# A change to a kernel

A Trainium2 kernel in raw Bass. Each change is traced through the code before it is run; then its result is given, and at the end why.

## The inputs

From the reference program:

~~~python
D_MODEL = 1024
BATCH = 1
SEQ = 256
DEPTH = 2
N_MIXERS = 2
Q_BLOCK = 128
ROPE_THETA = 10000.0
NORM_EPS = 1e-6
DIFF_HEAD_DIM = 64
DIFF_HEADS = D_MODEL // (2 * DIFF_HEAD_DIM)
DIFF_QK_WIDTH = DIFF_HEADS * 2 * DIFF_HEAD_DIM
DIFF_V_DIM = 2 * DIFF_HEAD_DIM
DIFF_V_WIDTH = DIFF_HEADS * DIFF_V_DIM
MLA_NOPE = 128
MLA_ROPE = 64
MLA_QK_DIM = MLA_NOPE + MLA_ROPE
MLA_V = 128
MLA_HEADS = D_MODEL // MLA_V
MLA_Q_LORA = 3 * D_MODEL // 8
MLA_KV_LORA = D_MODEL // 4
MLA_A_WIDTH = MLA_Q_LORA + MLA_KV_LORA + MLA_ROPE
N_GROUPS = 8
EXPERTS_PER_GROUP = 8
N_EXPERTS = N_GROUPS * EXPERTS_PER_GROUP
TOP_K = 2
EXPERT_FF = D_MODEL // 4
DEPTH_2 = 1
HEAD_DIM = 64
N_HEADS_SWA = D_MODEL // (2 * HEAD_DIM)
N_KV_SWA = max(1, N_HEADS_SWA // 4)
N_HEADS_FOX = D_MODEL // (2 * HEAD_DIM)
WINDOW = 128
BLOCK = 128
D_FF = ((8 * D_MODEL // 3 + 127) // 128) * 128
CONV_WIDTH = 3
EPS = 1e-6
NEG = -1e30
Q_A = N_HEADS_SWA * HEAD_DIM
KV_A = N_KV_SWA * HEAD_DIM
F_B = N_HEADS_FOX
def setup_inputs(seed=0):
    out = dict(first_inputs(seed))
    for name, value in second_inputs(seed + 1).items():
        if name != "x":
            out[name + "_2"] = value
    return out
def setup_inputs(seed=0):
    import zlib
    import numpy as np
    out = dict(_drawn_inputs(seed))
    spreads = {}
    factors = {'diff_lambda_k2': 4.106,
     'mla_q_a_norm': 5.603,
     'mla_kv_a_norm': 2.992,
     'mla_q_norm': 7.694,
     'mla_k_norm': 5.313,
     'moe_b_group': 3.882,
     'moe_b_expert': 3.93,
     'b_ada_2': 3.371,
     'g_attn_2': 7.717,
     'b_f_2': 3.42,
     'sinks_2': 170.309,
     'g_mlp_2': 4.803,
     'conv_b_2': 8.0}
    for name, (base, spread) in spreads.items():
        noise = np.random.default_rng([zlib.crc32(name.encode()), seed]).standard_normal(out[name].shape)
        drawn = base * np.exp(spread * noise) if base else spread * noise
        out[name] = __import__('jax').numpy.asarray(drawn.astype(out[name].dtype))
    for name, factor in factors.items():
        out[name] = (out[name] * factor).astype(out[name].dtype)
    return out
~~~

## The kernel

This version passes the check below. Parts that the changes do not touch are left out, as marked.

~~~python
import math
from contextlib import ExitStack
import numpy as np
import concourse.bass as bass
from concourse import mybir
ALU = mybir.AluOpType
ACT = mybir.ActivationFunctionType
F32 = mybir.dt.float32
I32 = mybir.dt.int32
AX = mybir.AxisListType.X
P = 128
S = 256
# ... lines 13 to 36 left out
HEADS = 8
# ... lines 38 to 75 left out
    before = (np.arange(P)[:, None] < np.arange(P)[None, :]).astype(np.float32)
# ... lines 77 to 81 left out
def build(nc, t, out):
    with ExitStack() as ctx:
# ... lines 84 to 93 left out
        def shared(kind, total):
            if kind not in counted_up:
                counted_up[kind] = [ctx.enter_context(nc.semaphore(kind)), 0]
            signal = Signal(*counted_up[kind])
            counted_up[kind][1] += total
            return signal
        X = sb("X", [P, TT, D])
# ... lines 101 to 103 left out
        A = sb("A", [P, 8192])
# ... lines 105 to 107 left out
        stat = sb("stat", [P, 512])
# ... lines 109 to 113 left out
        ident, ones, before = at["ident"], at["ones"], at["before"]
# ... lines 115 to 148 left out
        dve_step, pool_step = sem("dve_step"), sem("pool_step")
# ... lines 150 to 191 left out
        def norm_stage(tile_ready, gain, shift=None, extra=(), late_root=False):
            st = Stage()
            squares, rooted = shared("norm_squares", TT), shared("norm_rooted", TT)
            scaled = shared("norm_scaled", 0 if late_root else TT)
            turned, out_v, out_a = shared("norm_turned", 2 * TT), shared("norm_out_v", 4 * TT), shared("norm_out_a", 4 * TT)
            ssq, rstd = stat[:, 0:TT], stat[:, 2:2 + TT]
            def square(act, tt):
                tile_ready(act, tt)
                nc.scalar.activation(hn[:, tt, :], X[:, tt, :], ACT.Square,
                                     accum_out=ssq[:, tt:tt + 1]).then_inc(squares.sem, 1)
# ... lines 202 to 295 left out
        class OutStage:
            def __init__(self, blocks, add_to, heads_norm=None, gain=None):
                self.blocks, self.add_to, self.heads_norm, self.gain = blocks, add_to, heads_norm, gain
                self.summed, self.added = shared("block_summed", 2), shared("block_added", 2 * TT)
                self.turned = shared("turn_done", 4)
                self.out_v, self.out_a = shared("turn_out_v", TT), shared("turn_out_a", TT)
# ... lines 302 to 378 left out
            def vector(self, dve, i):
                if self.heads_norm:
                    if i in (HEADS - 2, 2 * HEADS - 2):
                        self.heads_norm(dve, i // HEADS, 0)
                    if i == HEADS + 1:
                        self.heads_norm(dve, 0, 1)
                if i == (HEADS + 2 if self.heads_norm else HEADS):
                    self.evac_heads(dve, 0, 1)
                if i == 2 * HEADS - 1:
                    self.add(dve, 0, 0)
# ... lines 389 to 392 left out
        def project_stage(name, ready, lhs, blocks, evac, fold=None, sbanks=(0, 1, 2, 3), turn_next=None, parted=None,
                          column=None):
            st = Stage()
            copied = shared("product_copied", TT * len(blocks))
# ... lines 397 to 400 left out
            def tensor(pe):
                for n, (w, parts) in enumerate(blocks):
# ... lines 403 to 431 left out
            for n, (w, parts) in enumerate(blocks):
# ... lines 433 to 440 left out
            def drain(eng):
                for n, (w, parts) in enumerate(blocks):
# ... lines 443 to 463 left out
        def turn_stage(name, ready, jobs, scalar_only=False, fill_ready=None, bank0=4):
# ... lines 465 to 467 left out
            turned, out_v, out_a = (shared("turn_done", len(fills)), shared("turn_out_v", by_scalar.count(False)),
                                    shared("turn_out_a", by_scalar.count(True)))
            def left(eng, f):
                (eng.wait_ge(*(out_a if by_scalar[f] else out_v)(by_scalar[0:f + 1].count(by_scalar[f]))))
            def tensor(pe):
                ready(pe)
                for f, fill in enumerate(fills):
# ... lines 475 to 478 left out
                    for k, (src, w, dst, scale) in enumerate(fill):
# ... lines 480 to 483 left out
            def evac(eng, scalar):
                for f, fill in enumerate(fills):
# ... lines 486 to 488 left out
                    for k, (src, w, dst, scale) in enumerate(fill):
# ... lines 490 to 499 left out
            def vector(dve):
                evac(dve, False)
# ... lines 502 to 509 left out
        def attention_stage(name, ready, heads, scale, bias, out, filler=None, mix=False, sink=0, squares=None,
# ... lines 511 to 515 left out
            scored, masked, maxed = (shared("head_scored", maps * items), shared("head_masked", maps * items),
                                     shared("head_maxed", TT * sink))
            exped, mixed, turned = (shared("head_exped", items), shared("head_mixed", items if mix else 0),
                                    shared("head_turned", items))
            copied, summed, stored = (shared("head_copied", items), shared("head_summed", items),
                                      shared("head_stored", items))
            nmax, den, rden, dsink = (stat[:, a:a + 6].rearrange("p (b m) -> p b m", b=3) for a in (16, 24, 32, 40))
# ... lines 523 to 529 left out
            def tensor(pe):
                ready(pe)
                def score(i):
# ... lines 533 to 537 left out
                    for m in range(maps):
                        pairs = heads[h][0][m]
                        for j, (q, k) in enumerate(pairs):
# ... lines 541 to 589 left out
            def vector(dve):
                def mask(i):
# ... lines 592 to 594 left out
                    for m in range(maps):
                        over_scale = bias(i, m, dve)
                        dve.wait_ge(*scored(maps * i + m + 1))
                        nc.vector.tensor_tensor_reduce(
                            out=SC[:, i % 3, m, 0:w], in0=scores(i, m)[:, 0:w], in1=over_scale, scale=-scale,
                            scalar=3e38, op0=ALU.add, op1=ALU.min, accum_out=nmax[:, i % 3, m:m + 1]).then_inc(masked.sem, 1)
# ... lines 601 to 647 left out
            def scalar(act):
                def exps(i):
# ... lines 650 to 652 left out
                    for m in range(maps):
                        if h >= sink:
                            act.wait_ge(*masked(maps * i + m + 1))
                        x = nc.scalar.activation(SC[:, i % 3, m, 0:w], SC[:, i % 3, m, 0:w], ACT.Exp, scale=-1.0,
                                                 bias=nmax[:, i % 3, m:m + 1], accum_out=den[:, i % 3, m:m + 1])
# ... lines 658 to 690 left out
        def start_sync(sp):
# ... lines 692 to 709 left out
            for k, name in enumerate(("q1", "k1", "q2", "k2")):
# ... lines 711 to 743 left out
        def setup_vector(dve):
# ... lines 745 to 749 left out
            nc.vector.tensor_reduce(lam[:, 0:2], pr, AX, ALU.add).then_inc(lam_dot.sem, 1)
# ... lines 751 to 759 left out
        nsink = stat[:, 48:56]
        def fold_rope(which):
            for qk in range(2):
                g = BC[:, 384 + 64 * qk:448 + 64 * qk] if which == 0 else qk_gain[:, qk, NOPE:MLA_QK]
                for tt in range(TT):
                    dv.done(nc.vector.tensor_tensor(gtab[:, qk, 0, tt, :], rope_tab[:, 0, tt, :], g, ALU.mult))
                    dv.done(nc.vector.tensor_tensor(gtab[:, qk, 1, tt, 0:32], rope_tab[:, 1, tt, 0:32], g[:, 32:64],
                                                    ALU.mult))
                    dv.done(nc.vector.tensor_tensor(gtab[:, qk, 1, tt, 32:64], rope_tab[:, 1, tt, 32:64], g[:, 0:32],
# ... lines 769 to 778 left out
        p1_sq, p1_ss, p1_rs = shared("head_sq", 8), shared("head_ss", 8), shared("head_rs", 8)
        sq1 = hn[:, 0, :].rearrange("p (b n) -> p b n", b=2)
        rot1 = hn[:, 1, :].rearrange("p (b n) -> p b n", b=2)
        def square_qk(act, n):
            if n >= 4:
                return
            for tt in range(TT):
# ... lines 786 to 789 left out
                nc.scalar.activation(sq1[:, j % 2, :], qk_rows[:, tt, n * NB:(n + 1) * NB], ACT.Square).then_inc(p1_sq.sem, 1)
        p1 = project_stage("p1", n1.tile, lambda c, tt: hT[:, c, tt * P:(tt + 1) * P], in_blocks, copy_qkv,
                           square_qk, turn_next=lambda pe: n1.turn(pe, 1), parted=first_half_in, column=n1.column)
        def rotate(dve, x, g, w, n_groups, qk, tt, t1, t2):
            cs = gtab[:, qk, 0, tt, :].unsqueeze(1).broadcast_to([P, n_groups, ROT])
            sn0 = gtab[:, qk, 1, tt, 0:32].unsqueeze(1).broadcast_to([P, n_groups, 32])
            sn1 = gtab[:, qk, 1, tt, 32:64].unsqueeze(1).broadcast_to([P, n_groups, 32])
# ... lines 797 to 801 left out
        def rope_vector(dve):
            for n in range(4):
                for tt in range(TT):
# ... lines 805 to 807 left out
                    nc.vector.tensor_reduce(stat[:, 64 + 8 * (j % 2):72 + 8 * (j % 2)],
                                            sq1[:, j % 2, :].rearrange("p (g d) -> p g d", d=ROT), AX,
# ... lines 810 to 814 left out
                    r = stat[:, 80 + 8 * (j % 2):88 + 8 * (j % 2)].unsqueeze(2).broadcast_to([P, 8, ROT])
                    dv.done(nc.vector.tensor_tensor(x, t1, r, ALU.mult))
            nc.vector.tensor_copy(stat[:, 8:9], stat[:, 64:65]).then_inc(p1_qk.sem, 1)
        def rope_gpsimd(pool):
            for j in range(8):
                pool.wait_ge(*p1_ss(j + 1))
                a, b = 64 + 8 * (j % 2), 80 + 8 * (j % 2)
                po.done(nc.gpsimd.tensor_scalar(stat[:, 96:104], stat[:, a:a + 8], 1.0 / ROT, EPS, ALU.mult, ALU.add))
                nc.gpsimd.tensor_tensor(stat[:, b:b + 8], stat[:, 96:104], half[:, 0:8], ALU.pow).then_inc(p1_rs.sem, 1)
        qkT = BC[:, 0:8192].rearrange("p (j s) -> p j s", s=S)
        jobs = []
        for h in range(HEADS):
            for qk in range(2):
                jobs.append((lambda tt, c0=qk * D + h * P: qk_rows[:, tt, c0:c0 + P], P, qkT[:, 2 * h + qk, :], None))
# ... lines 829 to 831 left out
        class Conditioning:
            def __init__(self, g0, g1, heads, at_bank):
# ... lines 834 to 837 left out
                self.copied = shared("mod_copied", total)
                self.stored = shared("mod_stored", 16 * total)
# ... lines 840 to 875 left out
        n_sq, n_rs, n_out = shared("sum_sq", TT * HEADS), shared("sum_rs", TT * HEADS), shared("sum_out", 4)
# ... lines 877 to 883 left out
        def sub_squares(act, i):
# ... lines 885 to 887 left out
            nc.scalar.activation(sub_sq[:, i % 2, :], hn[:, tt, h * P:(h + 1) * P], ACT.Square,
                                 accum_out=stat[:, 64 + i:65 + i]).then_inc(n_sq.sem, 1)
        def sub_norm(dve, tt, g):
# ... lines 891 to 893 left out
            nc.vector.tensor_tensor(o, o, stat[:, 80 + first:84 + first].unsqueeze(2).broadcast_to([P, 4, P]),
                                    ALU.mult).then_inc(n_out.sem, 1)
        def sub_gpsimd(pool):
            for i in range(TT * HEADS):
                pool.wait_ge(*n_sq(i + 1))
                ss = stat[:, 64 + i:65 + i]
                po.done(nc.gpsimd.tensor_scalar(ss, ss, 1.0 / P, EPS, ALU.mult, ALU.add))
                nc.gpsimd.tensor_tensor(stat[:, 80 + i:81 + i], ss, half[:, 0:1], ALU.pow).then_inc(n_rs.sem, 1)
# ... lines 902 to 910 left out
        def moe(layer, name, x_ready, x_free, rows_free, slots_free, filler, after_norm=None,
# ... lines 912 to 916 left out
            table_in, logits, gexp, gexp_in = (shared("table_in", 48), shared("logits", 1), shared("gexp", 2),
                                               shared("gexp_in", 1))
            picked, counted, ranked = shared("picked", 1), shared("counted", 2), shared("ranked", 1)
            rank_spread, ordered = shared("rank_spread", 1), shared("ordered", 1)
            diagonal, replicated, overflow = shared("diagonal", 1), shared("replicated", 1), shared("overflow", 1)
            one_hot, gathered = shared("one_hot", BLOCKS), shared("gathered", 2 * BLOCKS)
            tokens_v, tokens_a = shared("tokens_v", BLOCKS), shared("tokens_a", BLOCKS)
            exped, hid_ready, h_turned = (shared("gate_exped", BLOCKS), shared("hid_ready", BLOCKS),
                                          shared("hid_turned", BLOCKS))
            hT_ready, share_ready = shared("hidT_ready", BLOCKS), shared("share_ready", BLOCKS)
            hn_ready = shared("hn_ready", TT)
            rows_v, rows_a, last_share = shared("rows_v", BLOCKS), shared("rows_a", BLOCKS), shared("last_share", 1)
            VSTEPS = 7
            vstep = shared("block_step", VSTEPS * BLOCKS - 2)
            summed, added = shared("moe_summed", 4), shared("moe_added", 4)
# ... lines 932 to 980 left out
            restart = stat[:, 432:448]
# ... lines 982 to 984 left out
            def first_of(dst, values, top):
                dv.done(nc.vector.tensor_reduce(top, values, AX, ALU.max))
# ... lines 987 to 1000 left out
            def tensor(pe):
# ... lines 1002 to 1038 left out
                def gate_up(cap, weights, second_half=None):
                    for part in range(2):
                        ws = [u.rearrange("p (c f) -> p c f", c=DC) for u in weights[part]]
                        for c in range(DC):
                            if second_half and part == 0 and c == DC // 2:
                                second_half()
                            for q, u in enumerate(ws):
# ... lines 1046 to 1053 left out
                def down(cap, weights):
                    ws = [u.rearrange("p (c n) -> p c n", c=2) for u in weights]
                    for nb in range(2):
                        for c in range(2):
                            for q, u in enumerate(ws):
# ... lines 1059 to 1162 left out
            def vector(dve):
# ... lines 1164 to 1177 left out
                dv.done(nc.vector.tensor_reduce(e_logits, masked.rearrange("p t g e -> p t e g"), AX, ALU.add))
# ... lines 1179 to 1193 left out
                def columns():
                    dv.done(nc.vector.tensor_tensor(of_choice, oh, place_in.unsqueeze(1).broadcast_to([P, 2, TT, E]), ALU.mult))
                    dv.done(nc.vector.tensor_reduce(col, of_choice, AX, ALU.add))
# ... lines 1197 to 1237 left out
                dv.done(nc.vector.tensor_reduce(rank, hot_row, AX, ALU.add))
# ... lines 1239 to 1261 left out
                dv.done(nc.vector.tensor_reduce(g_sum, g_dist, AX, ALU.add))
# ... lines 1263 to 1269 left out
                dv.done(nc.vector.tensor_reduce(tmp[0:1, E:E + 1], tmp[0:1, 0:E], AX, ALU.max))
# ... lines 1271 to 1316 left out
                with dve.If(over > 0):
# ... lines 1318 to 1329 left out
                    wait(nc.vector.tensor_reduce(col, of_choice, AX, ALU.add))
# ... lines 1331 to 1357 left out
            def scalar(act):
# ... lines 1359 to 1365 left out
                nc.scalar.activation(stat[:, 9:10], half[:, 0:1], ACT.Copy).then_inc(f_down.sem, 1)
# ... lines 1367 to 1436 left out
            def gpsimd(pool):
# ... lines 1438 to 1443 left out
                nrm.root(pool)
                if after_norm:
                    after_norm(pool)
                pool.wait_ge(*overflow(1))
                pool.wait_ge(*rows_v(BLOCKS))
                over = pool.value_load(over_i[0:1, 0:1], min_val=0, max_val=S)
                with pool.If(over > 0):
                    with pool.Fori(0, E) as e:
                        pool.wait_ge(*f_down(e * WINDOWS + 1))
                        for k, w in enumerate((gate_w, up_w, down_w)):
                            pool.dma_start(f_weights[:, k * 2048:(k + 1) * 2048],
                                           w[bass.ds(e, 1), :, :].rearrange("e (p c) n -> p (e c n)", p=P)
                                           ).then_inc(f_full.sem, 16)
            def tile_done(eng, tt):
                eng.wait_ge(*added(2 * (tt + 1)))
            st.tensor, st.vector, st.scalar, st.gpsimd, st.sync = tensor, vector, scalar, gpsimd, sync
            st.product, st.add, st.ready = product, add, tile_done
            return st
        cond2 = Conditioning(1, 2, 8, 1)
        m1_base = len(units)
        def scored_by(stage, maps, item):
            return lambda eng: eng.wait_ge(*stage.scored(maps * (item + 1)))
        def a1_left(eng):
            a1.ready(eng)
            eng.wait_ge(*n_sq(TT * HEADS))
        first_half, second_half = scored_by(a1, 2, HEADS + 3), scored_by(a1, 2, 2 * HEADS - 1)
        m1 = moe(0, "m1", o1.ready, a1_left, t1.ready,
                 [(0, t1.ready), (1, t1.ready), (2, first_half), (3, second_half)], cond2)
        m1_units = (m1_base, m1_base + 3 * E)
        n2 = norm_stage(m1.ready, gains[:, 0, 1, :], late_root=True)
        A_WIDTH = MLA_Q + MLA_KV + ROT
        def copy_a(eng, n, tt, ps):
            n2.have_root(eng)
            return nc.scalar.activation(hn[:, tt, n * NB:n * NB + ps.shape[1]], ps, ACT.Copy, scale=n2.rstd[:, tt:tt + 1])
        pe_zeroed = sem("pe_zeroed")
        a_sq, a_rs = shared("sum_sq", 4), shared("sum_rs", 2)
        a_parts = [(0, MLA_Q), (MLA_Q, MLA_Q + MLA_KV)]
        def latent_scalar(act, k):
            a, b = a_parts[k]
            act.wait_ge(*pa.copied(2 * k + 2))
            for tt in range(TT):
                nc.scalar.activation(BC[:, k * 1024 + tt * 512:k * 1024 + tt * 512 + b - a], hn[:, tt, a:b], ACT.Square,
                                     accum_out=stat[:, 64 + 2 * k + tt:65 + 2 * k + tt]).then_inc(a_sq.sem, 1)
        pa = project_stage("pa", n2.tile, hT_lhs, square_units(t["mla_w_a"][0], A_WIDTH), copy_a, latent_scalar,
                           turn_next=lambda pe: n2.turn(pe, 1), column=n2.column)
        def latent_gpsimd(pool):
            pool.wait_ge(*pe_zeroed(1))
            for k, (a, b) in enumerate(a_parts):
                pool.wait_ge(*a_sq(2 * k + 2))
                r = stat[:, 448 + 2 * k:450 + 2 * k]
                po.done(nc.gpsimd.tensor_scalar(r, stat[:, 64 + 2 * k:66 + 2 * k], 1.0 / (b - a), EPS, ALU.mult, ALU.add))
                nc.gpsimd.tensor_tensor(r, r, half[:, 0:TT], ALU.pow).then_inc(a_rs.sem, 1)
        cT = BC[:, 8192:8192 + 5 * S].rearrange("p (c s) -> p c s", c=5)
        t3 = turn_stage("t3", lambda pe: pe.wait_ge(*pa.copied(2)),
                        [(lambda tt, c=c: hn[:, tt, c:MLA_Q:3], P, cT[:, c, :], mla_gain[:, c:c + 1]) for c in range(3)] +
                        [(lambda tt, c=c: hn[:, tt, MLA_Q + c:MLA_Q + MLA_KV:2], P, cT[:, 3 + c, :],
                          mla_gain[:, 3 + c:4 + c]) for c in range(2)],
                        fill_ready=lambda pe, f: pe.wait_ge(*pa.copied(2 if f == 0 else 4)))
        q_l = A[:, 0:3072].rearrange("p (t h d) -> p t h d", t=TT, h=HEADS)
        k_l = A[:, 3072:6144].rearrange("p (t h d) -> p t h d", t=TT, h=HEADS)
        v_l = A[:, 6144:8192].rearrange("p (t h d) -> p t h d", t=TT, h=HEADS)
        def copy_q(eng, n, tt, ps):
            eng.wait_ge(*a_rs(1))
            return nc.scalar.activation(q_l[:, tt, 2 * n:2 * n + 2, :], ps.rearrange("p (h d) -> p h d", h=2), ACT.Copy,
                                        scale=stat[:, 448 + tt:449 + tt])
        def copy_kv(eng, n, tt, ps):
            kv = ps.rearrange("p (h d) -> p h d", h=2)
            eng.wait_ge(*a_rs(2))
            r = stat[:, 450 + tt:451 + tt]
            nc.scalar.activation(k_l[:, tt, 2 * n:2 * n + 2, 0:NOPE], kv[:, :, 0:NOPE], ACT.Copy, scale=r)
            return nc.scalar.activation(v_l[:, tt, 2 * n:2 * n + 2, :], kv[:, :, NOPE:], ACT.Copy, scale=r)
        pq = project_stage("pq", lambda pe, tt: t3.ready(pe), lambda c, tt: cT[:, c, tt * P:(tt + 1) * P],
                           square_units(t["mla_w_qb"][0], 1536, kc=3, per=3, nb=2 * MLA_QK), copy_q,
                           lambda act, n: heads_scalar(act, (2 * n, 2 * n + 1)))
        kv_src = t["mla_w_kvb"][0].rearrange("(p c) n -> p c n", c=2)
        kv_blocks = []
        for n in range(2):
            u = plan(lambda a: a.rearrange("p (c n) -> p c n", c=2), kv_src[:, :, n * 1024:(n + 1) * 1024])
            for hf in range(2):
                kv_blocks.append((NB, [(u, lambda a, hf=hf: a.rearrange("p (c n) -> p c n", c=2)[:, :, hf * NB:(hf + 1) * NB],
# ... lines 1524 to 1530 stand in the diff
        L_HEADS = 2
        l_spare = (hn[:, :, :].rearrange("p t d -> p (t d)"), hT[:, :, :].rearrange("p c s -> p (c s)"))
        def l_squares(j):
            return l_spare[j % 2][:, 0:L_HEADS * MLA_QK].rearrange("p (h d) -> p h d", h=L_HEADS)
        def heads_scalar(act, items):
            for j in items:
                x, qk, tt = l_items[j]
# ... lines 1538 to 1550 stand in the diff
                nc.gpsimd.tensor_tensor(stat[:, b:b + n], mean, half[:, 0:n], ALU.pow).then_inc(l_rs.sem, 1)
        def heads_vector(dve):
            for tt in range(TT):
                nc.vector.tensor_copy(k_l[:, tt, :, NOPE:], hn[:, tt, MLA_Q + MLA_KV:A_WIDTH].unsqueeze(1)
                                      .broadcast_to([P, HEADS, ROT])).then_inc(l_pe.sem, 1)
# ... lines 1556 to 1571 stand in the diff
                nc.vector.tensor_tensor(x[:, :, 0:NOPE], x[:, :, 0:NOPE], r.broadcast_to([P, n, NOPE]), ALU.mult)
                nc.vector.tensor_tensor(x[:, :, NOPE:], t1_, r.broadcast_to([P, n, ROT]),
                                        ALU.mult).then_inc(l_qk.sem, 1)
                dve.wait_ge(*l_qk(j + 1))
        nopeT = BC[:, 0:16 * S].rearrange("p (h k s) -> p h k s", h=HEADS, k=2)
        peT = BC[:, 16 * S:32 * S].rearrange("p (h k s) -> p h k s", h=HEADS, k=2)
        def l_turn(name, x, k, **how):
            jobs = []
            for h in range(HEADS):
# ... lines 1581 to 1587 stand in the diff
            pool.wait_ge(*n2.rooted(TT))
            nc.gpsimd.memset(BC[ROT:P, 16 * S:32 * S], 0.0).then_inc(pe_zeroed.sem, 1)
        def l_turned(pe):
            pe.wait_ge(*pe_zeroed(1))
            t4q.ready(pe)
            t4k.ready(pe)
        def latent_head(h):
            pairs = [(lambda tt, x=x: x[:, h, 0, tt * P:(tt + 1) * P], lambda k0, k1, x=x: x[:, h, 1, k0:k1])
                     for x in (nopeT, peT)]
            return [pairs], lambda kt, m: v_l[:, kt, h, :]
        o2 = OutStage(square_units(t["mla_w_out"][0], D, order="(c p)"), add_x)
        a2 = attention_stage("a2", l_turned, [latent_head(h) for h in range(HEADS)], MLA_QK ** -0.5, causal_bias, o2)
        cond3 = Conditioning(2, 3, 8, 1)
        m2_base = len(units)
        def rows_turned(eng):
            t4q.ready(eng)
            t4k.ready(eng)
        first_half_2, second_half_2 = scored_by(a2, 1, HEADS + 3), scored_by(a2, 1, 2 * HEADS - 1)
        m2 = moe(1, "m2", o2.ready, a2.ready, rows_turned,
                 [(0, first_half_2), (2, first_half_2), (1, second_half_2), (3, second_half_2)], cond3, lambda pool: conditioning_gpsimd(pool),
                 lambda dve: conditioning_vector(dve))
        m2_units = (m2_base, m2_base + 3 * E)
        mod_in, mod_ready = sem("mod_in"), sem("mod_ready")
        b_cols = stat[:, 256:288].rearrange("p (k c) -> p k c", k=4)
        MOD = (0, 1, 3, 4)
        def conditioning_gpsimd(pool):
            cond3.ready(pool)
            for k, m in enumerate(MOD):
                pool.dma_start(modc[:, k, :], mod_dram[m * D:(m + 1) * D].rearrange("(p c) -> p c", c=DC)
                               ).then_inc(mod_in.sem, 16)
                pool.dma_start(b_cols[:, k, :], t["b_ada_2"][m * D:(m + 1) * D].rearrange("(p c) -> p c", c=DC)
                               ).then_inc(mod_in.sem, 16)
        def conditioning_vector(dve):
            dve.wait_ge(*mod_in(16 * 8))
            dv.done(nc.vector.tensor_tensor(modc[:, :, :], modc[:, :, :], b_cols, ALU.add))
            for k in range(2):
                dv.done(nc.vector.tensor_scalar(modc[:, 2 * k + 1, :], modc[:, 2 * k + 1, :], 1.0, None, ALU.add))
                i = nc.vector.tensor_tensor(modc[:, 2 * k + 1, :], modc[:, 2 * k + 1, :], gains2[:, k, :], ALU.mult)
            i.then_inc(mod_ready.sem, 1)
            dve.wait_ge(*mod_ready(1))
        n3 = norm_stage(m2.ready, modc[:, 1, :], shift=modc[:, 0, :], extra=[(mod_ready, 1)])
        z = A[:, 0:TT * HYB_IN].rearrange("p (t n) -> p t n", t=TT)
        QA, KA, VA, QB, KB, VB, FB = 0, 512, 640, 768, 1280, 1792, 2304
        in_src = t["w_in_2"].rearrange("(p c) n -> p c n", c=DC)
        def wide_unit(a):
            return a.rearrange("p (c n) -> p c n", c=DC)
        def z_unit(col):
            return plan(wide_unit, in_src[:, :, col:col + 2 * P])
        z_blocks = square_units(t["w_in_2"], 264, col0=VB + 2 * P)
        z_blocks.append((2 * P, [(z_unit(VB), wide_unit, DC, False)]))
        kv_unit = z_unit(KA)
        z_blocks.append((P, [(kv_unit, lambda a: wide_unit(a)[:, :, P:], DC, True)]))
        z_at = (VB + 2 * P, VB, VA)
        def copy_z(eng, n, tt, ps):
            return nc.scalar.activation(z[:, tt, z_at[n]:z_at[n] + ps.shape[1]], ps, ACT.Copy)
        pz = project_stage("pz", n3.tile, hT_lhs, z_blocks, copy_z, turn_next=lambda pe: n3.turn(pe, 1),
                           column=n3.column)
        kT = BC[:, 0:6 * S].rearrange("p (j s) -> p j s", s=S)
        qT = BC[:, 6 * S:14 * S].rearrange("p (j s) -> p j s", s=S)
        turned_units = [kv_unit] + [z_unit(col) for col in (QA, QA + 2 * P, QB, QB + 2 * P, KB, KB + 2 * P)]
        z_out_v, z_out_a = sem("z_out_v"), sem("z_out_a")
        def z_left(eng, f):
            eng.wait_ge(*(z_out_a if f % 2 else z_out_v)(f // 2 + 1))
        def channel_bank(f):
            return bank[(2, 3, 0, 1, 2, 3, 2)[f]]
        def channel_block(pe, f, b):
            u = turned_units[f]
            unit_here(pe, u)
            w = wide_unit(slot(u))
            for c in range(DC):
                i = nc.tensor.matmul(channel_bank(f)[:, b * S:(b + 1) * S], w[:, c, b * P:(b + 1) * P],
                                     hT[:, c, :], start=(c == 0), stop=(c == DC - 1))
            if f == 0 or b == 1:
                i.then_inc(unit_done.sem, 1)
        def channels_tensor(pe):
            for f in range(5):
                if f < 4:
                    pe.wait_ge(*pz.copied(4 if f < 2 else 6))
                else:
                    z_left(pe, f - 4)
# ... lines 1668 to 1683 left out
            def vector(self, dve, i):
                if i == 2:
                    channels_evac(dve, 6)
# ... lines 1687 to 1710 left out
        fox = stat[:, 288:288 + 5 * TT * HEADS].rearrange("p (k t h) -> p k t h", k=5, t=TT)
# ... lines 1712 to 1915 left out
        def mlp_vector(dve):
# ... lines 1917 to 1920 left out
            for j in range(PAIRS):
                for h in range(2):
# ... lines 1923 to 1936 left out
                    if h == 0:
                        dve.wait_ge(*raw_used(2 * j + 1))
                        nc.vector.tensor_copy(stat[:, 14:15], stat[:, 64:65]).then_inc(g_conv.sem, 1)
# ... lines 1940 to 1952 left out
        last_sq, last_rs, result = shared("sum_sq", 2), shared("sum_rs", 2), sem("result")
        def last_scalar(act):
            for tt in range(TT):
                act.wait_ge(*out_added(2 * tt + 2))
                nc.scalar.activation(hn[:, tt, :], X[:, tt, :], ACT.Square,
                                     accum_out=stat[:, tt:tt + 1]).then_inc(last_sq.sem, 1)
        def last_gpsimd(pool):
            for tt in range(TT):
                pool.wait_ge(*last_sq(tt + 1))
                r = stat[:, 2 + tt:3 + tt]
                po.done(nc.gpsimd.tensor_scalar(r, stat[:, tt:tt + 1], 1.0 / D, EPS, ALU.mult, ALU.add))
                nc.gpsimd.tensor_tensor(r, r, half[:, 0:1], ALU.pow).then_inc(last_rs.sem, 1)
        def last_scale(dve, tt):
            dve.wait_ge(*out_added(2 * tt + 2))
            dve.wait_ge(*last_rs(tt + 1))
            nc.vector.scalar_tensor_tensor(out=hn[:, tt, :], in0=X[:, tt, :], scalar=stat[:, 2 + tt:3 + tt], in1=g_fin,
                                           op0=ALU.mult, op1=ALU.mult).then_inc(result.sem, 1)
        block = ctx.enter_context(nc.Block())
        final_out = sem("final_out")
        @block.sync
        def _(sp):
            def load(first, last):
                for u in range(first, last):
                    load_unit(sp, u)
            start_sync(sp)
            load(4, m1_units[0])
            m1.sync(sp)
            load(m1_units[1], m2_units[0])
            m2.sync(sp)
            load(m2_units[1], len(units))
            for tt in range(TT):
                sp.wait_ge(*result(tt + 1))
                sp.dma_start(out[0, tt * P:(tt + 1) * P, :], hn[:, tt, :]).then_inc(final_out.sem, 16)
            sp.wait_ge(*final_out(16 * TT))
        @block.gpsimd
        def _(pool):
            po.eng = pool
            po.done(nc.gpsimd.memset(half[:, :], -0.5))
            n1.root(pool)
            rope_gpsimd(pool)
            sub_gpsimd(pool)
            m1.gpsimd(pool)
            n2.root(pool)
            rotary_zero_gpsimd(pool)
            latent_gpsimd(pool)
            heads_gpsimd(pool)
            m2.gpsimd(pool)
            n3.root(pool)
            tables_gpsimd(pool)
            gate1_gpsimd(pool)
            bias_gpsimd(pool)
            n4.root(pool)
            gate2_gpsimd(pool)
            last_gpsimd(pool)
        @block.scalar
        def _(act):
            act.dma_start(ident, t["constants"][:, 0:P]).then_inc(x_in[0].sem, 16)
            for tt in range(TT):
                n1.square(act, tt)
                n1.evac(act, tt, 1)
            setup_scalar(act)
            p1.drain(act)
            t1.scalar(act)
            a1.scalar(act)
            close_scalar(act, m1.norm)
            m1.scalar(act)
            close_scalar(act, n2)
            pa.drain(act)
            t3.scalar(act)
            pq.drain(act)
            pkv.drain(act)
            t4q.scalar(act)
            t4k.scalar(act)
            a2.scalar(act)
            close_scalar(act, m2.norm)
            m2.scalar(act)
            close_scalar_ahead(act, n3)
            pz.drain(act)
            forget_scalar(act)
            for f in (1, 3):
                channels_evac(act, f)
            a3.scalar(act)
            close_scalar(act, n4)
            mlp_scalar(act)
            last_scalar(act)
        @block.vector
        def _(dve):
            dv.eng = dve
            nc.vector.memset(pT[:, 0:NB], 0.0).then_inc(cleared.sem, 1)
            for tt in range(TT):
                n1.evac(dve, tt, 0)
            setup_vector(dve)
            rope_vector(dve)
            t1.vector(dve)
            a1.vector(dve)
            close_vector_late(dve, o1, m1.norm)
            m1.vector(dve)
            close_vector_late(dve, m1, n2, first_added=False)
# ... lines 2051 to 2056 stand in the diff
            m2.vector(dve)
            close_vector_ahead(dve, m2, n3)
            forget_vector(dve)
            gate_vector(dve, 0)
            a3.vector(dve)
            close_vector(dve, o3, n4)
            mlp_vector(dve)
        @block.tensor
        def _(pe):
            pe.wait_ge(*cleared(1))
            def multiply_cleared():
                nc.tensor.matmul(bank[3][:, :], pT[:, 0:P], pT[:, 0:NB], start=True, stop=True)
            for _ in range(2):
                multiply_cleared()
            n1.turn(pe, 0)
            multiply_cleared()
            p1.tensor(pe)
            t1.tensor(pe)
            a1.tensor(pe)
            close_tensor(pe, o1, m1.norm)
            m1.tensor(pe)
            close_tensor_short(pe, m1, n2)
            pa.tensor(pe)
            t3.tensor(pe)
            pq.tensor(pe)
            pkv.tensor(pe)
            t4q.tensor(pe)
            t4k.tensor(pe)
            a2.tensor(pe)
            close_tensor(pe, o2, m2.norm)
            m2.tensor(pe)
            close_tensor_short(pe, m2, n3)
            pz.tensor(pe)
            channels_tensor(pe)
            a3.tensor(pe)
            close_tensor(pe, o3, n4)
            mlp_tensor(pe)
INPUTS = ["x", "attn_norm", "ffn_norm", "diff_w_in", "diff_q_norm", "diff_k_norm", "diff_lambda_q1",
          "diff_lambda_k1", "diff_lambda_q2", "diff_lambda_k2", "diff_subln", "diff_w_out", "mla_w_a",
          "mla_q_a_norm", "mla_kv_a_norm", "mla_w_qb", "mla_w_kvb", "mla_q_norm", "mla_k_norm", "mla_w_out",
          "moe_w_group", "moe_b_group", "moe_w_expert", "moe_b_expert", "moe_w_gate", "moe_w_up", "moe_w_down",
          "c_2", "w_ada_2", "b_ada_2", "g_attn_2", "w_in_2", "b_f_2", "sinks_2", "w_out_2", "g_mlp_2", "w_up_2",
          "conv_w_2", "conv_b_2", "w_down_2", "g_final_2"]
def kernel(**inputs):
    import concourse.bacc as bacc
    from concourse.bass_utils import run_bass_kernel_spmd
    nc = bacc.Bacc("TRN2", target_bir_lowering=False, num_devices=1)
    arrays, tensors = {}, {}
    for name in INPUTS:
        a = np.ascontiguousarray(inputs[name])
        arrays["in_" + name] = a
        tensors[name] = nc.dram_tensor("in_" + name, a.shape, mybir.dt.from_np(a.dtype), kind="ExternalInput").ap()
    arrays["in_constants"] = shape_constants()
    tensors["constants"] = nc.dram_tensor("in_constants", arrays["in_constants"].shape, F32,
                                          kind="ExternalInput").ap()
    out = nc.dram_tensor("out_0", (1, S, D), F32, kind="ExternalOutput").ap()
    build(nc, tensors, out)
    r = run_bass_kernel_spmd(nc, [arrays], core_ids=[0])
    return r.results[0]["out_0"]
~~~

## The check

Each version is built for the chip and then run in the instruction-level simulator with its race detector on. The run must end, and the outputs must be finite and agree with the reference within bounds. A version can fail by a data race, a semaphore race, a deadlock, NaN or inf, wrong values, a read of memory that it has not written, or a refusal by the build. The simulator fills memory that was never written with NaN and refuses most reads of bytes that still belong to an earlier tile.

## Change 1, to the kernel above

~~~diff
--- before.py
+++ after.py
@@ -1524,7 +1524,7 @@
                                         2, hf == 0)]))
         def q_left(pe, tt):
             pe.wait_ge(*pq.copied(8))
-        l_sq, l_ss, l_rs = shared("head_sq", 16), shared("head_ss", 16), shared("head_rs", 16)
+        l_sq, l_rs = shared("head_sq", 16), shared("head_rs", 16)
         l_pe, l_qk = sem("l_pe"), sem("l_qk")
         l_items = [(x[:, tt, 2 * n:2 * n + 2, :], qk, tt) for qk, x in enumerate((q_l, k_l))
                    for n in range(4) for tt in range(TT)]
@@ -1538,13 +1538,19 @@
                 act.wait_ge(*l_pe(2))
                 act.wait_ge(*(pkv if qk else pq).copied(j % 8 // 2 * 2 + 2))
                 if j >= 2:
-                    act.wait_ge(*l_ss(j - 1))
-                nc.scalar.activation(l_squares(j), x, ACT.Square).then_inc(l_sq.sem, 1)
+                    act.wait_ge(*l_rs(j - 1))
+                for h in range(L_HEADS):
+                    at_sum = 64 + 8 * (j % 2) + h
+                    i = nc.scalar.activation(l_squares(j)[:, h, :], x[:, h, :], ACT.Square,
+                                             accum_out=stat[:, at_sum:at_sum + 1])
+                i.then_inc(l_sq.sem, 1)
         pkv = project_stage("pkv", q_left, lambda c, tt: cT[:, 3 + c, tt * P:(tt + 1) * P], kv_blocks, copy_kv,
                             lambda act, n: heads_scalar(act, (8 + 2 * n, 9 + 2 * n)))
         def heads_gpsimd(pool):
             for j in range(len(l_items)):
-                pool.wait_ge(*l_ss(j + 1))
+                pool.wait_ge(*l_sq(j + 1))
+                if j >= 2:
+                    pool.wait_ge(*l_qk(j - 1))
                 a, b, n = 64 + 8 * (j % 2), 80 + 8 * (j % 2), L_HEADS
                 mean = stat[:, a + 32:a + 32 + n]
                 po.done(nc.gpsimd.tensor_scalar(mean, stat[:, a:a + n], 1.0 / MLA_QK, EPS, ALU.mult, ALU.add))
@@ -1556,16 +1562,8 @@
             dve.wait_ge(*l_pe(2))
             n = L_HEADS
             t1_, t2_ = (a[:, 1536:1536 + n * ROT].rearrange("p (h d) -> p h d", h=n) for a in l_spare)
-            def sums(j):
+            for j, (x, qk, tt) in enumerate(l_items):
                 dve.wait_ge(*l_sq(j + 1))
-                if j >= 2:
-                    dve.wait_ge(*l_rs(j - 1))
-                nc.vector.tensor_reduce(stat[:, 64 + 8 * (j % 2):64 + 8 * (j % 2) + n], l_squares(j), AX,
-                                        ALU.add).then_inc(l_ss.sem, 1)
-            for j, (x, qk, tt) in enumerate(l_items):
-                if tt == 0:
-                    sums(j)
-                    sums(j + 1)
                 rotate(dve, x[:, :, NOPE:], None, ROT, n, qk, tt, t1_, t2_)
                 dve.wait_ge(*l_rs(j + 1))
                 r = stat[:, 80 + 8 * (j % 2):80 + 8 * (j % 2) + n].unsqueeze(2)
@@ -1581,7 +1579,7 @@
                 jobs.append((lambda tt, h=h: x[:, tt, h, 0:NOPE], P, nopeT[:, h, k, :], mla_gain[:, 5 + k:6 + k]))
                 jobs.append((lambda tt, h=h: x[:, tt, h, NOPE:], ROT, peT[0:ROT, h, k, :], None))
             return turn_stage(name, lambda pe: pe.wait_ge(*l_qk(8 * k + 8)), jobs, **how)
-        t4q = l_turn("t4q", q_l, 0, scalar_only=True)
+        t4q = l_turn("t4q", q_l, 0)
         t4k = l_turn("t4k", k_l, 1, bank0=6)
         def rotary_zero_gpsimd(pool):
             m1.ready(pool, 1)
@@ -2051,6 +2049,7 @@
             fold_rope(1)
             t3.vector(dve)
             heads_vector(dve)
+            t4q.vector(dve)
             t4k.vector(dve)
             a2.vector(dve)
             close_vector_late(dve, o2, m2.norm)
~~~

### Trace

1. The diff, hunk by hunk.
- Hunk 1: `l_ss` (`head_ss`, 16) is dropped; `l_sq` and `l_rs` stay.
- Hunk 2: ScalarE waits `l_rs(j - 1)` instead of `l_ss(j - 1)`; one Square per head with `accum_out` into `stat[:, 64 + 8*(j%2) + h]`; only the last head increments `l_sq`. GpSimd waits `l_sq(j + 1)` and, for j ≥ 2, `l_qk(j - 1)`.
- Hunk 3: VectorE `sums` is removed; the loop waits `l_sq(j + 1)` before `rotate`.
- Hunk 4: `t4q` loses `scalar_only=True`; touches `turn_out_v`, `turn_out_a`, PSUM banks from `bank0=4`.
- Hunk 5: `t4q.vector(dve)` is added after `heads_vector`.

2. Counts. `head_sq` gets one increment per item, 16 items, total 16 as declared. `head_ss` is otherwise named only by `p1_ss`, declared earlier with base 0, so its base is unchanged. `l_rs` and `l_qk` increments are untouched.

3. Item order. j = 8·qk + 2n + tt. `pq` calls `heads_scalar` with (2n, 2n+1), `pkv` with (8+2n, 9+2n). Sum columns: even j uses 64, 65; odd j uses 72, 73. Means: 96, 97 and 104, 105. Roots: 80, 81 and 88, 89. Each `accum_out` is a [128,1] fp32 SBUF column, as in `sub_squares`; input and output are [128,192] SBUF. ScalarE writes both sum columns before GpSimd reads them, matching `stat[:, a:a + n]` with n = 2.

4. Sum columns, reuse between items. Can Square j overwrite the sums of j−2 unread? j=2: ScalarE waits `l_rs(1)`, raised by the pow of item 0, which follows `po.done(tensor_scalar(mean, stat[:, a:a+n]...))`, the read. j=9 waits `l_rs(8)` (item 7, odd columns); j=15 waits `l_rs(14)` (item 13). Closed by `act.wait_ge(*l_rs(j - 1))`.

5. Sum columns, first trips against the latent sums. `latent_scalar` accumulates into columns 64..67 and `latent_gpsimd` reads 64, 65 (k=0) and 66, 67 (k=1). Item 0 now writes 64, 65 from ScalarE. It waits `pq.copied(2)`, and `copy_q` first waits `a_rs(1)`, raised by the pow after the k=0 read. Columns 66, 67 are not written by any item. The earlier ScalarE write to 64, 65 completed before `a_sq(2)`, upstream of `a_rs(1)`. Item 1 writes 72, 73, last used in `sub_squares`/`sub_gpsimd`, which precede `latent_gpsimd` on GpSimd, with a later `po.done` after each read. That order reaches ScalarE through `a_rs(1)`.

6. Both heads under one increment. `i.then_inc(l_sq.sem, 1)` sits on head 1 only, yet GpSimd reads head 0's sum too. The Trainium skill, "PSUM — Partial Sum Buffer", states that the ScalarE queue is strict FIFO and that an update attached to an engine instruction fires on its completion. The two instructions write disjoint bytes. Head 0's result is covered by FIFO order plus the completion of head 1; `copy_kv` signals two ScalarE writes the same way, with only the second returned. The reader is on another engine and waits on the semaphore, so the same-engine stale-read warning does not bear on it.

7. Root columns. GpSimd's pow j writes `stat[:, b:b+n]`; VectorE item j−2 reads it through `r` in two multiplies, the second raising `l_qk`. The old order came through `sums`; now `pool.wait_ge(*l_qk(j - 1))` gives it: j=2 needs `l_qk` ≥ 1 (item 0), j=15 needs ≥ 14 (item 13). VectorE reads after `l_rs(j + 1)`. Both directions are ordered.

8. The rows x. ScalarE squares x of item j; VectorE rotates and scales x in place. `dve.wait_ge(*l_sq(j + 1))` precedes `rotate`, so ScalarE's read is complete. `l_pe(2)` still guards the rope copy into `k_l`.

9. The scratch `l_squares(j)`: `hn` flat 0:384 for even j, `hT` flat 0:384 for odd j. No engine reads it now. Write after write, j against j−2: `l_rs(j - 1)` follows GpSimd's `l_sq(j - 1)`, hence Square j−2 completed. `t1_`, `t2_` occupy 1536:1664, disjoint from 0:384. First writes keep the waits `l_pe(2)` and `pq.copied(2)` and the same bytes; splitting by head adds none.

10. Waits removed with `sums`: `l_sq(j+1)` (kept, step 8), `l_rs(j-1)` (moved to ScalarE, step 4), the `l_ss` increment (replaced in steps 4 and 7). Nothing is left unguarded.

11. A cycle? ScalarE j needs GpSimd j−2. GpSimd j needs ScalarE j and VectorE j−2. VectorE j needs ScalarE j and GpSimd j. Trips: S0, S1 free; G0, G1; V0, V1; S2 after G0; G2 after S2, V0. S8 additionally needs `pkv.copied(2)`, which comes behind `pkv.tensor`, which needs `pq.copied(8)`; the drain lines are left out, but S6, S7 wait `pq.copied(8)` and need G4, G5, which need V2, V3, none of which wait on `pkv.tensor`. Every arrow points to a smaller index or upstream, through j=15.

12. `t4q` with VectorE evacuation. TensorE order: `pkv.tensor`, `t4q.tensor` (waits `l_qk(8)`), `t4k.tensor` (waits `l_qk(16)`). Fills flagged False in `by_scalar` are now evacuated by VectorE after all 16 items. TensorE stalls in `t4q` on `left(eng, f)` until `heads_vector` ends. Does `heads_vector` need anything from TensorE after `t4q`? Items 8..15 need `pkv.copied`, and `pkv.tensor` is issued before `t4q.tensor`. ScalarE runs `pkv.drain` before `t4q.scalar`. So no loop closes. VectorE order `t4q.vector`, `t4k.vector` matches TensorE's order.

13. Semaphore totals. `shared("turn_out_v", by_scalar.count(False))` and `turn_out_a` are computed from `by_scalar`, so bases of `t4k` and `o2` shift with it. Does VectorE increment `turn_out_v` in declaration order? t1, `o1` inside `a1.vector`, t3, t4q, t4k, then `o2` inside `a2.vector` and `o3` inside `a3.vector`; the added call sits between t3 and t4k, as declared. One engine increments each semaphore, so each wait value has one meaning.

14. PSUM banks. `t4q` starts at bank 4, `t4k` at bank 6. The lines that map fills to banks, the `ready` of the stage and the waits in `evac` are left out. The printed `left` picks `out_a` or `out_v` by `by_scalar[f]`, so the bank reuse wait follows the engine that evacuates. VectorE may read PSUM and write SBUF; destinations `nopeT[:, h, 0, :]` and `peT[0:64, h, 0, :]` lie in `BC`, with scale `mla_gain[:, 5:6]` or None, operands of the kind `t4k.vector` handles with k=1.

15. `BC` overlap for VectorE writes. `peT` spans 4096:8192, `cT` starts at 8192, so no clash with `pkv` reads. `nopeT` 0:4096 held the latent squares, finished before `a_sq`, upstream of `l_qk`. The memset covers partitions 64..127, disjoint from rows 0..63. VectorE's evacuation follows its own in-place writes of `q_l` via `l_qk`.

16. Values. The accumulator sums fp32 squares along 192 columns per head, the same quantity as the removed reduce, up to rounding order.

17. Weighing. No fault follows from the printed lines. The riskiest new access is GpSimd's write of roots at columns 80/88 against VectorE's read two items earlier, closed by `pool.wait_ge(*l_qk(j - 1))`; next is head 0's sum under head 1's increment, covered in step 6. Residual risk lies in the unprinted lines of `turn_stage`. The version is expected to pass.

Verdict before the run: it passes the check (chance of passing: 82 in 100).

### Result

The version passed the check. It also gave the right result on a Trainium2 chip.

## Why change 1 passed

A near version failed with a data race:

~~~text
RaceCondition: Single-core race (core 0)
WRITE(stat) without proper synchronization with prior op READ(stat) which is DVE instruction #589, but this WRITE is only synchronized with DVE instructions through #584.
Prior Instruction I-4082 : DVE TensorTensor wait:S[head_rs]>=9 out=[dt.float32@A_set:[[8192, 128], [192, 2], [1, 128]]] in=[dt.float32@A_set:[[8192, 128], [192, 2], [1, 128]], dt.float32@stat_set+80:[[512, 128], [1, 2], [0, 128]]] op=AluOpType.mult 
[cut]
~~~

From that version to this one:

~~~diff
--- before.py
+++ after.py
@@ -1550,4 +1550,6 @@
             for j in range(len(l_items)):
                 pool.wait_ge(*l_sq(j + 1))
+                if j >= 2:
+                    pool.wait_ge(*l_qk(j - 1))
                 a, b, n = 64 + 8 * (j % 2), 80 + 8 * (j % 2), L_HEADS
                 mean = stat[:, a + 32:a + 32 + n]
~~~

The weak place is the pair of root columns in `stat`, 80, 81 for even j and 88, 89 for odd j. GpSimd's pow for item j overwrites them while VectorE item j−2 may still read them through `r`. In the old code the order came through `sums`: VectorE raised `l_ss` after `dve.wait_ge(*l_qk(j + 1))` of the earlier items, and GpSimd waited on it. With `sums` gone, `l_sq` comes from ScalarE, which waits on `l_pe(2)`, the `copied` count of `pq` or `pkv` and GpSimd's own `l_rs(j - 1)`, so nothing in that chain passes through VectorE item j−2.

`pool.wait_ge(*l_qk(j - 1))` restores it: `l_qk` reaches j−1 when the second multiply of item j−2 completes. The rule, from the Trainium skill, "Trainium Architecture — The Big Picture": engines synchronize only through semaphores.

The near version lacks that wait. Its message names a WRITE of `stat` against I-4082, a multiply with `wait:S[head_rs]>=9` reading `stat_set+80`. `p1_rs` takes 8 first, so 9 is `l_rs(1)`: item 0, the 128-column multiply. The writer is cut from the message; in the printed lines of this stage only the pow of an even item writes columns 80, 81, and item 2 is the next to do so. On a chip, item 0 could then be scaled by item 2's roots (not run).

The trace in hindsight. Step 7 decided it: it named the root columns, the lost order through `sums` and the wait `l_qk(j - 1)`, with j=2 needing 1 and j=15 needing 14; the near version's message points at item 0's read of column 80. Steps 11, 12 and 14 rested on left-out lines of the drain and `turn_stage`, and step 13 on left-out lines for when `o2` raises `turn_out_v`; the pass settles them for the check. Step 6, both sums under one increment, leaned on FIFO order and `copy_kv`; the detector accepted it, and the chip run gave right values without proving the order.

To carry over. When a stage is removed from a chain of engines that reuse two alternating slots, list the orders its semaphore carried indirectly. For each slot, check that the writer of item j still waits on the reader of item j−2.
